# A change to a kernel

A Trainium2 kernel in Tile. Each change is traced through the code before it is run; then its result is given, and at the end why.

## The inputs

From the reference program:

~~~python
D_MODEL = 2048
BATCH = 1
SEQ = 256
DEPTH = 1
CHUNK = 64
SB_HEADS = 8
SB_HEAD_DIM = 128
SB_WIDTH = SB_HEADS * SB_HEAD_DIM
Q_BLOCK = 128
SGU_GROUPS = 8
SGU_GROUP_DIM = 128
SGU_WIDTH = SGU_GROUPS * SGU_GROUP_DIM
SGU_BLOCK = 128
N_BRANCHES = 2
IN_COLS = 3 * SB_WIDTH + 2 * SGU_WIDTH + N_BRANCHES * D_MODEL
N_GROUPS = 4
EXPERTS_PER_GROUP = 8
N_EXPERTS = N_GROUPS * EXPERTS_PER_GROUP
TOP_K_INNER = 2
D_EXPERT = 512
EXPERT_BLOCK = 128
LN_EPS = 1e-5
DEEPNORM_ALPHA = (2.0 * DEPTH) ** 0.25
DEEPNORM_BETA = (8.0 * DEPTH) ** -0.25
kernel_name = "chunk_causal_hybrid_sb_sgu_hmoe_deepnorm"
_drawn_inputs = setup_inputs
def setup_inputs(seed: int = 0) -> dict:
    key = jax.random.key(seed)
    ks = jax.random.split(key, 24)
    f32 = jnp.float32
    d = D_MODEL
    def nrm(k, shape, scale):
        return jax.random.normal(k, shape, f32) * scale
    return {
        "x": nrm(ks[0], (BATCH, SEQ, d), 1.0),
        "c": nrm(ks[1], (BATCH, d), 1.0),
        "w_ada": nrm(ks[2], (DEPTH, d, 6 * d), d ** -0.5),
        "b_ada": nrm(ks[3], (DEPTH, 6 * d), 0.01),
        "w_in": nrm(ks[4], (DEPTH, d, IN_COLS), d ** -0.5),
        "sgu_w": nrm(ks[5], (DEPTH, SGU_GROUPS, SGU_BLOCK, SGU_BLOCK), 0.5 * SGU_BLOCK ** -0.5),
        "sgu_b": 1.0 + nrm(ks[6], (DEPTH, SGU_GROUPS, SGU_BLOCK), 0.02),
        "sgu_ln_g": 1.0 + nrm(ks[7], (DEPTH, SGU_WIDTH), 0.02),
        "sgu_ln_b": nrm(ks[8], (DEPTH, SGU_WIDTH), 0.02),
        "w_proj_a": nrm(ks[9], (DEPTH, SB_WIDTH, d), SB_WIDTH ** -0.5),
        "w_proj_b": nrm(ks[10], (DEPTH, SGU_WIDTH, d), SGU_WIDTH ** -0.5),
        "w_out": nrm(ks[11], (DEPTH, d, d), DEEPNORM_BETA * d ** -0.5),
        "ln1_g": 1.0 + nrm(ks[12], (DEPTH, d), 0.02),
        "ln1_b": nrm(ks[13], (DEPTH, d), 0.02),
        "w_group": nrm(ks[14], (DEPTH, d, N_GROUPS), d ** -0.5),
        "b_group": nrm(ks[15], (DEPTH, N_GROUPS), 0.01),
        "w_router": nrm(ks[16], (DEPTH, d, N_EXPERTS), d ** -0.5),
        "b_router": nrm(ks[17], (DEPTH, N_EXPERTS), 0.01),
        "w_gate": nrm(ks[18], (DEPTH, N_EXPERTS, d, D_EXPERT), d ** -0.5),
        "w_up": nrm(ks[19], (DEPTH, N_EXPERTS, d, D_EXPERT), d ** -0.5),
        "w_down": nrm(ks[20], (DEPTH, N_EXPERTS, D_EXPERT, d), DEEPNORM_BETA * D_EXPERT ** -0.5),
        "ln2_g": 1.0 + nrm(ks[21], (DEPTH, d), 0.02),
        "ln2_b": nrm(ks[22], (DEPTH, d), 0.02),
    }
def setup_inputs(seed=0):
    import zlib
    import numpy as np
    out = dict(_drawn_inputs(seed))
    spreads = {}
    factors = {'b_ada': 4.654,
     'sgu_b': 8.0,
     'sgu_ln_g': 36.078,
     'sgu_ln_b': 36.112,
     'b_group': 64.0,
     'b_router': 19.984,
     'ln2_g': 7.489,
     'ln2_b': 7.803}
    for name, (base, spread) in spreads.items():
        noise = np.random.default_rng([zlib.crc32(name.encode()), seed]).standard_normal(out[name].shape)
        drawn = base * np.exp(spread * noise) if base else spread * noise
        out[name] = __import__('jax').numpy.asarray(drawn.astype(out[name].dtype))
    for name, factor in factors.items():
        out[name] = (out[name] * factor).astype(out[name].dtype)
    return out
~~~

## The kernel

This version passes the check below. Parts that the changes do not touch are left out, as marked.

~~~python
import math
from contextlib import ExitStack
import concourse.bass as bass
import concourse.tile as tile
from concourse import mybir
from concourse._compat import with_exitstack
F32 = mybir.dt.float32
F32R = mybir.dt.float32r
I32 = mybir.dt.int32
AF = mybir.ActivationFunctionType
ALU = mybir.AluOpType
AX = mybir.AxisListType
D = 2048
KT = 16
NT = 2
T = 256
H = 8
G = 8
NE = 32
EPS = 1e-5
ALPHA = 2.0 ** 0.25
FAR = 1000.0
NST = 4
NW = 6
# ... lines 25 to 36 left out
def trunk_kernel(ctx, tc, x, c_t, w_ada1, w_ada2, b_ada, b_adac, w_in, sgu_wt, sgu_b, sgu_ln, w_pr, w_o, w_r, b_r,
                 w_gu, w_down, ln1_c, ln1_g, ln1_b, ln2_g, ln2_b, out):
    nc = tc.nc
    E = mybir.EngineType
    ctx.enter_context(tc.manual_schedule(engines={E.SP, E.Pool}))
    cp = ctx.enter_context(tc.tile_pool(name="consts", bufs=1))
    wk = ctx.enter_context(tc.tile_pool(name="work", bufs=1))
    ps = ctx.enter_context(tc.tile_pool(name="psum", bufs=1, space=bass.MemoryType.PSUM))
    V, S, P, TE = nc.vector, nc.scalar, nc.gpsimd, nc.tensor
    def m8(name, dt=F32):
        return wk.tile([128, D], dt, name=name, tag="m8", bufs=NM8)
    def w8(name, dt=F32):
        return wk.tile([128, D], dt, name=name, tag="w", bufs=NW)
    def k4(name, dt=F32):
        return wk.tile([128, 1024], dt, name=name, tag="k4", bufs=1)
    def k2(name, dt=F32):
        return wk.tile([128, 512], dt, name=name, tag="k2", bufs=4)
    def k1(name, dt=F32):
        return wk.tile([128, 256], dt, name=name, tag="k1", bufs=5)
    def pa(name):
        return ps.tile([128, 512], F32, name=name, tag="pa", bufs=4)
    def pb(name):
        return ps.tile([128, 512], F32, name=name, tag="pb", bufs=4)
    def blocks(t, n=4):
        return [t[:, 512 * i:512 * (i + 1)] for i in range(n)]
    def row_bcast(v):
        return bass.AP(tensor=v.tensor, offset=v.offset, ap=[[0, 128], [1, D]])
    ring = [cp.tile([128, D], F32, name=f"ring{i}") for i in range(NST)]
    at = [0]
    def chunk(src, cond=None):
        t = ring[at[0] % len(ring)]
        at[0] += 1
        dst = t if len(src.shape) == 2 else t.rearrange("p (a b) -> p a b", a=src.shape[1])
        if cond is None:
            nc.sync.dma_start(dst, src)
        else:
            nc.sync.dma_start(dst, src, cond=cond)
        return t
    cact = cp.tile([128, KT], F32, name="cact")
    S.dma_start(cact, c_t)
    bcol = cp.tile([128, 6 * KT], F32, name="bcol")
    S.dma_start(bcol, b_adac)
    brc = cp.tile([36, 1], F32, name="brc")
    S.dma_start(brc, b_r)
    lnc = cp.tile([128, 2, G], F32, name="lnc")
    S.dma_start(lnc, sgu_ln)
    wr = cp.tile([128, KT, 36], F32, name="wr")
    S.dma_start(wr, w_r)
    l1c = cp.tile([128, 3, KT], F32, name="l1c")
    S.dma_start(l1c[:, 0:2], ln1_c)
    ones = cp.tile([128, 128], F32, name="ones")
    V.memset(ones, 1.0)
    V.memset(l1c[:, 2:3], 1.0)
    before = cp.tile([128, 128], F32, name="before")
    P.affine_select(before, ones, [[1, 128]], ALU.is_gt, 0.0, base=0, channel_multiplier=-1)
    notbefore = cp.tile([128, 128], F32, name="notbefore")
    V.tensor_scalar(notbefore, before, -1.0, 1.0, op0=ALU.mult, op1=ALU.add)
    ident = cp.tile([128, 128], F32, name="ident")
    P.affine_select(ident, ones, [[1, 128]], ALU.is_equal, 0.0, base=0, channel_multiplier=-1)
    quart = cp.tile([128, 1], F32, name="quart")
    V.memset(quart, 0.0)
    for r in range(4):
        V.memset(quart[32 * r:32 * r + 1], 1.0)
    eps = cp.tile([128, 1], F32, name="eps")
    V.memset(eps, EPS)
    desc = cp.tile([128, 8], F32, name="desc")
    P.iota(desc, pattern=[[-1, 8]], base=8, channel_multiplier=0, allow_small_or_imprecise_dtypes=True)
    slotc = cp.tile([128, 11], F32, name="slotc")
    V.memset(slotc, -1.0)
    for r in range(4):
        P.iota(slotc[32 * r:32 * r + 32, 0:1], pattern=[[0, 1]], base=0, channel_multiplier=1,
               allow_small_or_imprecise_dtypes=True)
    for h in range(2):
        P.iota(slotc[64 * h:64 * h + 64, 1 + h:9:2], pattern=[[64, 4]], base=32, channel_multiplier=1,
# ... lines 111 to 116 stand in the diff
    V.tensor_scalar(bcol[:, 4 * KT:5 * KT], bcol[:, 4 * KT:5 * KT], 1.0, None, op0=ALU.add)
    def stats(parts, name):
        st = wk.tile([128, 4, 6], F32, name=f"st_{name}", tag="st", bufs=4)
        for i, p in enumerate(parts):
            V.bn_stats(st[:, i], p)
        return moments(st, len(parts), name)
    def moments(st, n, name):
        mv = wk.tile([128, 4], F32, name=f"mv_{name}", tag="mv", bufs=4)
        V.bn_aggr(mv[:, 0:2], st[:, :n])
        S.activation(mv[:, 3:4], mv[:, 1:2], AF.Sqrt, bias=eps)
        V.reciprocal(mv[:, 2:3], mv[:, 3:4])
        return mv
    nT = [m8(f"nT{i}") for i in range(2)]
    def turn_x():
        X = []
        for n in range(NT):
            t = m8(f"x{n}")
            nc.sync.dma_start(t, x[n * 128:(n + 1) * 128])
            X.append(t)
        for n in range(NT):
            mv = stats(blocks(X[n]), f"x{n}")
            V.tensor_scalar(X[n], X[n], mv[:, 0:1], mv[:, 2:3], op0=ALU.subtract, op1=ALU.mult)
        for kp in range(8):
            pt = pb(f"pt{kp}")
            for k in range(2):
                for n in range(NT):
                    TE.transpose(pt[:, k * 256 + n * 128:k * 256 + (n + 1) * 128],
                                 X[n][:, (2 * kp + k) * 128:(2 * kp + k + 1) * 128], ident)
            S.copy(nT[kp // 4][:, (kp % 4) * 512:(kp % 4 + 1) * 512], pt)
    def split(w):
        wh, wl = w8("wh", F32R), w8("wl", F32R)
        S.copy(wh, w)
        V.tensor_sub(wl, w, wh)
        return wh, wl
    def split_out(dh, dl, src):
        S.copy(dh, src)
        V.tensor_sub(dl, src, dh)
    def mm3(acc, lh, ll, rh, rl, first, last):
        TE.matmul(acc, lh, rh, start=first, stop=False)
        TE.matmul(acc, lh, rl, start=False, stop=False)
        TE.matmul(acc, ll, rh, start=False, stop=last)
    big = wk.tile([128, KT * SLOTS], F32R, name="hT", tag="big", bufs=1)
    hh, hl = big[:, :2 * D], big[:, 2 * D:4 * D]
    def hT(part, kt, c0=0, c1=256):
        return part[:, kt * 256 + c0:kt * 256 + c1]
    w_at = [0]
    def in_chunk():
        i = w_at[0]
        w_at[0] += 1
        return split(chunk(w_in[i]))
    def row_part(accs, parts, kts, w, c0, first, last):
        wh, wl = parts
        for k, kt in enumerate(kts):
            s = slice(k * w + c0, k * w + c0 + 512)
            for n in range(NT):
                mm3(accs[n], hT(hh, kt, n * 128, n * 128 + 128), hT(hl, kt, n * 128, n * 128 + 128),
                    wh[:, s], wl[:, s], first and k == 0, last and kt == kts[-1])
    def col_part(accs, parts, kts, w, c0):
        wh, wl = parts
        for t in range(4):
            for k, kt in enumerate(kts):
                s = slice(k * w + c0 + t * 128, k * w + c0 + (t + 1) * 128)
                mm3(accs[t // 2][:, (t % 2) * 256:(t % 2 + 1) * 256], wh[:, s], wl[:, s], hT(hh, kt), hT(hl, kt),
                    k == 0, kt == kts[-1])
    def col_tile(name, parts=None):
        wh, wl = parts or in_chunk()
        acc = pa(name)[:, :256]
        for kt in range(KT):
            s = slice(kt * 128, (kt + 1) * 128)
            mm3(acc, wh[:, s], wl[:, s], hT(hh, kt), hT(hl, kt), kt == 0, kt == KT - 1)
        return acc
    cols = {n: cp.tile([128, KT], F32, name=n) for n in ("sh1", "sc1", "sh2", "sc2")}
    def ada_part(v, src, k0, wd):
        pg = pb(f"pg{v}")
        comp = k2(f"comp{v}")[:, :wd]
        for i, a in enumerate(src):
            w = chunk(a)
            for k in range(D // wd):
                kt = D // wd * i + k
                col, ws = csg[:, kt:kt + 1], w[:, wd * k:wd * (k + 1)]
                if v == 1:
                    j = kt % 4
                    TE.matmul(pg[32 * j:32 * j + 32, :wd], col.to_broadcast([128, 32]), ws, start=kt < 4, stop=kt >= 12)
                elif kt == 0:
                    V.tensor_scalar(comp, ws, col, None, op0=ALU.mult)
                else:
                    V.scalar_tensor_tensor(comp, ws, col, comp, op0=ALU.mult, op1=ALU.add)
            if i < len(src) - 1:
                yield
        nb = wd // 128
        if v == 1:
            S.copy(comp, pg[:, :wd])
            pg = pb("pcols")
        for b in range(nb):
            TE.matmul(pg[:, b:b + 1], comp[:, b * 128:(b + 1) * 128], quart if v == 1 else ones[:, 0:1],
                      start=True, stop=True)
        V.tensor_add(cols["sc1" if v == 1 else "sh1"][:, k0:k0 + nb], pg[:, 0:nb],
                     bcol[:, v * KT + k0:v * KT + k0 + nb])
# ... lines 215 to 223 left out
    sva = [[pa(f"sv{g}{n}") for n in range(NT)] for g in range(2)]
    def park(dst, acc, first):
        if first:
            S.copy(dst, acc)
        else:
            V.tensor_add(dst, dst, acc)
    def in_stage(kts):
        w = D // len(kts)
        first, last = kts[0] == 0, kts[-1] == KT - 1
# ... lines 233 to 236 left out
        for dst in (None, sut, qT, kT_, vtv):
            for g in range(2):
                c0 = g * 512 % w
# ... lines 240 to 253 left out
    gate1, gate2 = [None], [None]
# ... lines 255 to 293 left out
    def grow(extra):
        nonlocal ring
        r = at[0] % len(ring)
        ring = ring[r:] + ring[:r] + extra
        at[0] = 0
    def shrink(gone):
        nonlocal ring
        r = at[0] % len(ring)
        ring = [t for t in ring[r:] + ring[:r] if not any(t is g for g in gone)]
        at[0] = 0
# ... lines 304 to 308 left out
    for kts, ahead, pace in (((0, 1), ada_half(1), PACE0), ((2, 3), ada_stage(1), PACE2),
                             (range(4, 8), ada_stage(2), PACE1), (range(8, 12), ada_stage(3), PACE3)):
# ... lines 311 to 317 left out
    nc.sync.dma_start(bsg, bass.AP(tensor=sgu_b.tensor, offset=sgu_b.offset, ap=[[0, 128], [1, 1024]]))
    last = in_stage(range(12, 16))
# ... lines 320 to 338 left out
    for n in range(NT):
        mv = stats(blocks(svv[:, n], 2), f"sv{n}")
# ... lines 341 to 408 left out
    heads.enter_context(tc.manual_schedule(engines={E.PE, E.Activation, E.DVE}))
# ... lines 410 to 413 left out
    for b in range(4):
# ... lines 415 to 424 left out
        S.copy(kept[2 * b + 1], acc)
# ... lines 426 to 435 left out
    def mT(part, kt, c0=0, c1=256):
        return part[kt // 8][:, (kt % 8) * 256 + c0:(kt % 8) * 256 + c1]
    for i in range(KT):
# ... lines 439 to 446 left out
        wh, wl = split(chunk(w_pr[i]))
        for b, (oh, ol, sg) in enumerate(((oah, oal, sa), (obh, obl, sb))):
            acc = pa(f"pr{i}{b}")[:, :256]
            for k in range(8):
                s = slice((b * 8 + k) * 128, (b * 8 + k + 1) * 128)
                t = slice(k * 256, (k + 1) * 256)
                mm3(acc, wh[:, s], wl[:, s], oh[:, t], ol[:, t], k == 0, k == 7)
            V.tensor_mul(sg, sg, acc)
        P.tensor_add(sa, sa, sb)
        split_out(mT(mh, i), mT(ml, i), sa)
        ada_step(ADAM[i])
    big = wk.tile([128, KT * SLOTS], F32, name="tl", tag="big", bufs=1)
    t_ = [big[:, n * D:(n + 1) * D] for n in range(NT)]
    l1g, l1b = big[:, 2 * D:3 * D], big[:, 3 * D:4 * D]
    for n in range(NT):
        S.dma_start(t_[n], x[n * 128:(n + 1) * 128])
    S.dma_start(l1g, row_bcast(ln1_g))
    S.dma_start(l1b, row_bcast(ln1_b))
    g1 = m8("g1")
    for j in range(4):
        pe = pb("pe")
        TE.matmul(pe, ident[32 * j:32 * j + 32, 32 * j:32 * j + 1].to_broadcast([32, 128]),
                  gate1[0][32 * j:32 * j + 32, :], start=True, stop=True)
        S.copy(g1[:, j * 512:(j + 1) * 512], pe)
    dummy = cp.tile([128, 1], F32, name="dummy")
    st1 = [wk.tile([128, 4, 6], F32, name=f"st_t{n}", tag="st", bufs=4) for n in range(NT)]
    def residual(g, n, acc):
        s = slice(g * 512, (g + 1) * 512)
        y = k2("yt")
        V.tensor_mul(y, acc, g1[:, s])
        V.scalar_tensor_tensor(t_[n][:, s], t_[n][:, s], ALPHA, y, op0=ALU.mult, op1=ALU.add)
        V.bn_stats(st1[n][:, g], t_[n][:, s])
    plT = pb("plT")[:36, :256]
    def turn(kp):
        pt = pb(f"ptr{kp}")
        for k in range(2):
            for n in range(NT):
                TE.transpose(pt[:, k * 256 + n * 128:k * 256 + (n + 1) * 128],
                             t_[n][:, (2 * kp + k) * 128:(2 * kp + k + 1) * 128], ident)
        tT = k2("tT")
        S.copy(tT, pt)
        return tT
    def route(kp, tT):
        for k in range(2):
            kt = 2 * kp + k
            TE.matmul(plT, wr[:, kt], tT[:, k * 256:(k + 1) * 256], start=kt == 0, stop=kt == KT - 1)
    c4 = cp.tile([36, 4], F32, name="c4")
    rowc = cp.tile([128, 4, 36], F32, name="rowc")
    def fold_shift():
        pr0 = pb("pr0")
        for kt in range(KT):
            TE.matmul(pr0[:36, 0:1], wr[:, kt], cols["sh2"][:, kt:kt + 1], start=kt == 0, stop=kt == KT - 1)
        V.tensor_add(c4[:, 3:4], pr0[:36, 0:1], brc)
        V.tensor_mul(wr, wr, cols["sc2"][:, :, None].to_broadcast([128, KT, 36]))
    def fold_scale():
        pr1 = pb("pr1")
        for kt in range(KT):
            TE.matmul(pr1[:36, 0:3], wr[:, kt], l1c[:, :, kt], start=kt == 0, stop=kt == KT - 1)
        V.tensor_copy(c4[:, 0:3], pr1[:36, 0:3])
        V.tensor_mul(wr, wr, l1c[:, 1, :, None].to_broadcast([128, KT, 36]))
    def fold_rows():
        prc = pb("prc")
        for i in range(4):
            TE.transpose(prc[:, i * 64:i * 64 + 36], c4[:, i:i + 1].to_broadcast([36, 128]), ident[:36, :36])
        V.tensor_copy(rowc, prc[:, :256].rearrange("p (i e) -> p i e", i=4)[:, :, :36])
    for g in range(4):
        accs = [pa(f"y{g}{n}") for n in range(NT)]
        for q in range(4):
            wh, wl = split(chunk(w_o[g * 4 + q]))
            for n in range(NT):
                for k in range(4):
                    kt = 4 * q + k
                    s = slice(k * 512, (k + 1) * 512)
# ... lines 520 to 522 left out
            if g < 2 and q in (1, 3):
                (fold_shift, fold_scale, fold_rows, int)[2 * g + q // 2]()
        if g < 3:
            for n in range(NT):
                residual(g, n, accs[n])
        if g == 2:
            S.activation(dummy, st1[1][:, 2, 0:1], AF.Sqrt, bias=eps, scale=0.0)
        if g > 0:
            for kp in (2 * g - 2, 2 * g - 1):
                route(kp, turn(kp))
    ctx.enter_context(tc.manual_schedule(engines={E.PE, E.Activation, E.DVE}))
    xa = [w8(f"xa{n}") for n in range(NT)]
    nh = [m8(f"nh{n}", F32R) for n in range(NT)]
    nl = [m8(f"nl{n}", F32R) for n in range(NT)]
    nst = at[0] % NST
    ring = ring[nst:] + ring[:nst]
    ring += [w8(f"ringw{i}") for i in range(4)] + [m8(f"ringm{i}") for i in range(4)]
# ... lines 540 to 554 stand in the diff
        c = wk.tile([128, 8], F32, name=f"sc{n}", tag=f"sc{n}")
        V.scalar_tensor_tensor(xa[n], xa[n], mv[:, 2:3], l1b, op0=ALU.mult, op1=ALU.add, accum_out=c[:, 0:1])
        V.tensor_scalar(c[:, 1:2], c[:, 0:1], -1.0 / D, None, op0=ALU.mult)
        V.scalar_tensor_tensor(c[:, 6:7], mv[:, 0:1], -1.0, mv[:, 2:3], op0=ALU.mult, op1=ALU.mult)
        sc[n] = (mv, c)
    def norm_b(n):
        c = sc[n][1]
        S.activation(nh[n], xa[n], AF.Square, bias=c[:, 1:2], accum_out=c[:, 2:3])
        S.activation(c[:, 3:4], c[:, 2:3], AF.Sqrt, bias=eps, scale=1.0 / D)
    def norm_c(n):
        mv, c = sc[n]
        V.reciprocal(c[:, 4:5], c[:, 3:4])
        V.tensor_mul(c[:, 5:6], c[:, 1:2], c[:, 4:5])
    def normed(n, dst):
        c = sc[n][1]
        S.activation(dst, xa[n], AF.Identity, bias=c[:, 5:6], scale=c[:, 4:5])
    def part(n):
        mv, c = sc[n]
        V.scalar_tensor_tensor(tmp[:, n], rowc[:, 1], c[:, 6:7], rowc[:, 0], op0=ALU.mult, op1=ALU.add)
        V.scalar_tensor_tensor(tmp[:, n], rowc[:, 2], c[:, 1:2], tmp[:, n], op0=ALU.mult, op1=ALU.add)
        V.scalar_tensor_tensor(lg[:, n], pl[:, n * 64:n * 64 + 36], mv[:, 2:3], tmp[:, n], op0=ALU.mult, op1=ALU.add)
    def rt(shape, name):
        return wk.tile([128] + shape, F32, name=name, tag=name)
    lg = rt([NT, 36], "lg")
    pp = rt([2, NT, NE], "pp")
    rw = rt([2, NT, NE], "rw")
    tmp = pp.rearrange("p a n e -> p (a n e)")[:, :NT * 36].rearrange("p (n e) -> p n e", n=NT)
    residual(3, 0, accs[0])
    mvs = [moments(st1[0], 4, "t0")]
    residual(3, 1, accs[1])
    mvs.append(moments(st1[1], 4, "t1"))
# ... lines 586 to 591 left out
    S.copy(lT[:36], plT)
    pl = pb("pl")
    for n in range(NT):
        TE.transpose(pl[:, n * 64:n * 64 + 36], lT[:36, n * 128:(n + 1) * 128], ident[:36, :36])
    ioslot = k2("ioslot")
    P.iota(ioslot, pattern=[[1, 512]], base=0, channel_multiplier=0, allow_small_or_imprecise_dtypes=True)
# ... lines 598 to 603 left out
    c = sc[0][1]
    V.tensor_scalar(t_[0], xa[0], c[:, 1:2], c[:, 4:5], op0=ALU.add, op1=ALU.mult)
# ... lines 606 to 609 left out
    for n in range(NT):
        P.tensor_sub(nl[n], t_[n], nh[n])
    for n in range(NT):
        V.scalar_tensor_tensor(lg[:, n], lg[:, n], sc[n][1][:, 4:5], rowc[:, 3], op0=ALU.mult, op1=ALU.add)
    eh = rt([3, NE], "eh")
    V.memset(eh[:, 2:3], 0.0)
    def first_max(vals, w, name):
        m = rt([NT, 1], name + "m")
        V.tensor_reduce(m, vals, axis=AX.X, op=ALU.max)
        oh = rt([NT, w], name + "o")
        V.tensor_tensor(oh, vals, m.to_broadcast([128, NT, w]), op=ALU.is_equal)
        V.tensor_mul(oh, oh, desc[:, None, :w].to_broadcast([128, NT, w]))
        f = rt([NT, 1], name + "f")
        V.tensor_reduce(f, oh, axis=AX.X, op=ALU.max)
        V.tensor_tensor(oh, oh, f.to_broadcast([128, NT, w]), op=ALU.is_equal)
# ... lines 625 to 627 left out
    gob = go[:, :, :, None].to_broadcast([128, NT, 4, 8])
    el = rw[:, 0].rearrange("p n (g e) -> p n g e", g=4)
    V.tensor_mul(el, lg[:, :, 4:36].rearrange("p n (g e) -> p n g e", g=4), gob)
    ig = rt([NT, 8], "ig")
    V.tensor_reduce(ig, el.rearrange("p n g e -> p n e g"), axis=AX.X, op=ALU.add)
    m1, o1 = first_max(ig, 8, "e1")
    ig2 = rt([NT, 8], "ig2")
    V.scalar_tensor_tensor(ig2, o1, -1e30, ig, op0=ALU.mult, op1=ALU.add)
    m2, o2 = first_max(ig2, 8, "e2")
    ee = rt([2, NT, NE], "ee")
    for k, o in ((0, o1), (1, o2)):
        V.tensor_tensor(ee[:, k].rearrange("p n (g e) -> p n g e", g=4), gob,
                        o[:, :, None, :].to_broadcast([128, NT, 4, 8]), op=ALU.mult)
    V.tensor_add(eh[:, 0:2], ee[:, 0], ee[:, 1])
    pcn = pb("pcn")[:NE, :128]
    for n in range(NT):
        TE.matmul(pcn, eh[:, n], ones, start=n == 0, stop=n == NT - 1)
    cntT = k1("cntT")[:NE, :128]
    V.tensor_copy(cntT, pcn)
    pk = pb("pk")
    TE.matmul(pk[:, :96], before, eh.rearrange("p a e -> p (a e)"), start=True, stop=False, skip_group_check=True)
    TE.matmul(pk[:, 32:64], ones, eh[:, 0], start=False, stop=False, skip_group_check=True)
    TE.matmul(pk[:, :96], cntT, before[:NE, None, :NE].to_broadcast([NE, 3, NE]), start=False, stop=True,
              skip_group_check=True)
    for n in range(NT):
        TE.matmul(pk[:, 96:128], ones, eh[:, n], start=n == 0, stop=n == NT - 1, skip_group_check=True)
    ge = rt([NT, 4], "ge")
    V.tensor_tensor(ge, gl, gm.to_broadcast([128, NT, 4]), op=ALU.subtract)
    S.activation(ge, ge, AF.Exp)
    w2 = rt([NT, 1], "w2")
    V.tensor_sub(w2, m2, m1)
    S.activation(w2, w2, AF.Exp)
    for n in range(NT):
        S.activation(xa[n], xa[n], AF.Copy, scale=ALPHA)
    pos = pk[:, :64].rearrange("p (n e) -> p n e", n=NT)
    for k in range(2):
        V.tensor_mul(pp[:, k], ee[:, k], pos)
    p2 = rt([2, NT], "p2")
    V.tensor_reduce(p2, pp, axis=AX.X, op=ALU.add)
    hot = k4("hot", F32R)
    for n in range(NT):
        ht = k2("ht")
# ... lines 670 to 684 stand in the diff
        pg = pb("pgat")
        s = slice(kt * 128, (kt + 1) * 128)
        for n in range(NT):
            TE.matmul(pg, nh[n][:, s], hot[:, n * 512:(n + 1) * 512], start=n == 0, stop=False)
            TE.matmul(pg, nl[n][:, s], hot[:, n * 512:(n + 1) * 512], start=False, stop=n == NT - 1)
        if kt % 2:
            V.tensor_scalar(xs[:, kt, :512], pg, cols["sc2"][:, kt:kt + 1], cols["sh2"][:, kt:kt + 1], op0=ALU.mult,
                            op1=ALU.add)
# ... lines 693 to 698 stand in the diff
        V.tensor_reduce(pg_, ge, axis=AX.X, op=ALU.add)
        V.reciprocal(pg_, pg_)
        w1 = rt([NT, 1], "w1")
        V.tensor_scalar(w1, w2, 1.0, None, op0=ALU.add)
        V.reciprocal(w1, w1)
        V.tensor_mul(w1, w1, pg_)
        V.tensor_mul(w2, w2, w1)
        V.tensor_mul(pp[:, 0], ee[:, 0], w1.to_broadcast([128, NT, NE]))
        V.tensor_mul(pp[:, 1], ee[:, 1], w2.to_broadcast([128, NT, NE]))
        V.tensor_add(rw[:, 1], pp[:, 0], pp[:, 1])
        far = rt([NT, NE], "far")
        V.tensor_scalar(far, eh[:, 0:2], -FAR, FAR, op0=ALU.mult, op1=ALU.add)
        V.tensor_tensor(far, far, first[:, None, :].to_broadcast([128, NT, NE]), op=ALU.subtract)
        V.tensor_tensor(rw[:, 0], pos, far, op=ALU.add)
    def weights_turned():
        prt = pb("prt")
# ... lines 715 to 721 stand in the diff
    ring[8:8] = [m8(f"ringl{i}") for i in range(2)]
    at[0] = 0
    def gate2_halves():
        for b in range(2):
            for h in range(2):
                j = 2 * b + h
                for r in range(2):
                    S.copy(g64[64 * h + 32 * r:64 * h + 32 * r + 32, b], gate2[0][32 * j:32 * j + 32, :])
    P.memset(y4, 0.0)
    xw = k4("xw").rearrange("p (k s) -> p k s", k=KT)
    def slot_rows(psl, col, sl=None):
        sl = k1("sl") if sl is None else sl
        V.tensor_scalar(sl, psl[:, :256], slotc[:, col:col + 1], None, op0=ALU.is_equal)
        V.tensor_mul(sl, sl, psl[:, 256:])
        return sl
    def add_rows(sl, y, done=None):
        for n in range(NT):
            for j in range(4):
                po = pb("po")
                TE.matmul(po, sl(j)[:, n * 128:(n + 1) * 128], y(j), start=True, stop=True)
                s = xa[n][:, 512 * j:512 * (j + 1)]
# ... lines 743 to 749 stand in the diff
            pn = pa("pgun")
        for c in range(8):
            w = gu[c].rearrange("p (k a f) -> p k a f", k=2, a=2)
            if before_c:
                before_c(c)
            for k in range(2):
                kt = 2 * c + k
                st, sp = kt == 0, kt == KT - 1
                if narrow:
                    for j in range(4):
                        TE.matmul(pn[32 * j:32 * j + 32, :256].rearrange("p (a f) -> p a f", a=2), narrow[0][:, kt],
                                  w[:, k, :, 128 * j:128 * (j + 1)], start=st, stop=sp)
                if wide:
                    for j in range(2):
                        TE.matmul(pw[64 * j:64 * j + 64, :].rearrange("p (a f) -> p a f", a=2), xw[:, kt],
                                  w[:, k, :, 256 * j:256 * (j + 1)], start=st, stop=sp)
        def act(p, w):
            sg, hb, hbT = [own[0][:, 256 * i:256 * (i + 1)] for i in range(3)] if own else \
                (k1("sg"), k1("hb"), k1("hbT"))
            S.activation(sg[:, :w], p[:, :w], AF.Silu)
            V.tensor_mul(hb[:, :w], sg[:, :w], p[:, w:2 * w])
            pt = pa("ptr")
            for i in range(w // 128):
                TE.transpose(pt[:, i * 128:(i + 1) * 128], hb[:, i * 128:(i + 1) * 128], ident)
            S.copy(hbT[:, :w], pt[:, :w])
# ... lines 775 to 798 stand in the diff
                             gate2[0][32 * n:32 * n + 32, :])
        if wide:
            ys = []
            for b in range(2):
                y = own[1][:, 512 * b:512 * (b + 1)] if own else k2("yw")
                V.tensor_mul(y, pdw[b], g64[:, b])
                ys.append(y)
# ... lines 806 to 821 stand in the diff
        if rep == 128:
            lhs = lhs.to_broadcast([32, 128])
        else:
            t = k1("selt")[:32, :128]
            V.tensor_copy(t.rearrange("p (e s) -> p e s", s=rep), lhs[:, :, None].to_broadcast([32, c1 - c0, rep]))
            lhs = t
        TE.matmul(psl, lhs, rwT[:32], start=True, stop=True)
        return psl
    def rows0(c):
        if c == 0:
            gather(0)
            gather(1)
        if c < 7:
            gather(2 * c + 2)
            gather(2 * c + 3)
        if c == 2:
            weights()
# ... lines 839 to 845 stand in the diff
            V.tensor_copy(xw, xs[:, :, bass.ds(f + off, 64)])
            expert(t[:8], t[8:], None, (rows, 1 + 2 * i), own=own)
        with tc.If(vm > 96):
            v0 = nc.values_load(cnt[:1, 0:1], min_val=0, max_val=T)
            with tc.If(v0 > 32):
                for t, src in zip(r, sources(0)):
                    nc.sync.dma_start(t, src)
                rest(0, r, lambda: sel_rows(0, 1, 128), 0)
            with tc.For_i(0, NE, 1) as e:
                ve = nc.values_load(cnt[:1, bass.ds(e, 1)], min_val=0, max_val=T)
                with tc.If(ve > 96):
                    for t, src in zip(r, sources(bass.ds(e, 1))):
                        nc.sync.dma_start(t, src.rearrange("a p c -> (a p) c"))
                    rc = wk.tile([128, 2, NT], F32, name="rc", tag="rc")
                    V.tensor_copy(rc, rw[:, :, :, bass.ds(e, 1)].rearrange("p a n e -> p a (n e)"))
                    def rows():
                        psl = pb("pslf")
                        for n in range(NT):
                            for a in range(2):
                                TE.transpose(psl[:, a * 256 + n * 128:a * 256 + (n + 1) * 128],
                                             rc[:, a, n:n + 1].to_broadcast([128, 128]), ident)
                        return psl
                    rest(e, r, rows, 1)
                    with tc.If(ve > 160):
# ... lines 870 to 960 stand in the diff
        return np.asarray(i[name])
    w = a("w_in")[0]
    def turned(c0, n):
        return w[:, c0:c0 + n * 128].reshape(16, 128, n, 128).transpose(2, 1, 0, 3).reshape(n, 128, 2048)
    def rows(m, c0, n):
        return m[:, c0:c0 + n * 512].reshape(4, 4, 128, n, 512).transpose(3, 0, 2, 1, 4).reshape(n * 4, 128, 2048)
    ga, gb = turned(5120, 16), turned(7168, 16)
    begin = np.stack([w[:512, c:c + 1024].reshape(2, 2, 128, 1024).transpose(0, 2, 1, 3)
                      for c in (4096, 3072, 0, 1024, 2048)], 1)
    first = np.stack([rows(w, c, 1) for c in (4096, 4608, 3072, 3584, 0, 512, 1024, 1536, 2048, 2560)], 1)[1:]
    w_in = np.concatenate([begin.reshape(10, 128, 2048), first.reshape(30, 128, 2048), np.stack([ga, gb], 1).reshape(32, 128, 2048)])
    pr = np.stack([a("w_proj_a")[0], a("w_proj_b")[0]])
    pr = pr.reshape(2, 8, 128, 16, 128).transpose(3, 2, 0, 1, 4).reshape(16, 128, 2048)
    w_r = np.concatenate([a("w_group")[0], a("w_router")[0]], 1).reshape(16, 128, 36).transpose(1, 0, 2)
    gu = np.stack([a("w_gate")[0], a("w_up")[0]], 2)
    gu = gu.reshape(32, 8, 2, 128, 2, 512).transpose(0, 1, 3, 2, 4, 5).reshape(32, 8, 128, 2048)
    wa = a("w_ada")[0]
# ... lines 978 to 981 left out
    arrays = dict(
        x=a("x")[0], c_t=a("c")[0].reshape(16, 128).T, w_ada1=wa1, w_ada2=wa2, b_ada=a("b_ada")[0],
        b_adac=a("b_ada")[0].reshape(96, 128).T, w_in=w_in,
# ... lines 985 to 987 left out
        b_r=np.concatenate([a("b_group")[0], a("b_router")[0]])[:, None], w_gu=gu, w_down=a("w_down")[0],
        ln1_c=np.stack([a("ln1_b")[0].reshape(16, 128), a("ln1_g")[0].reshape(16, 128)]).transpose(2, 0, 1),
        ln1_g=a("ln1_g")[0], ln1_b=a("ln1_b")[0], ln2_g=a("ln2_g")[0], ln2_b=a("ln2_b")[0])
# ... lines 991 to 1003 left out
~~~

## The check

Each version is built for the chip and then run in the instruction-level simulator with its race detector on. The run must end, and the outputs must be finite and agree with the reference within bounds. A version can fail by a data race, a semaphore race, a deadlock, NaN or inf, wrong values, a read of memory that it has not written, or a refusal by the build. The simulator fills memory that was never written with NaN and refuses most reads of bytes that still belong to an earlier tile. Tile gives a tile its slot at its first write; tiles of one tag take their slots in the order in which the code first writes them, while other ready work may be reordered; a deadlock over slots is found when the kernel is built.

## Change 1, to the kernel above

~~~diff
--- before.py
+++ after.py
@@ -111,6 +111,17 @@
                allow_small_or_imprecise_dtypes=True)
         P.iota(slotc[64 * h:64 * h + 64, 9 + h:10 + h], pattern=[[0, 1]], base=0, channel_multiplier=1,
                allow_small_or_imprecise_dtypes=True)
+    place = cp.tile([32, NE], F32, name="place")
+    V.memset(place[:, 0:1], NE - 1.0)
+    for c0, c1, st, base in ((1, 17, 2, 8), (2, 18, 2, 0), (17, 32, 1, 16)):
+        P.iota(place[:, c0:c1:st], pattern=[[1, (c1 - c0) // st]], base=base, channel_multiplier=0,
+               allow_small_or_imprecise_dtypes=True)
+    erow = cp.tile([32, NE], F32, name="erow")
+    P.iota(erow, pattern=[[1, NE]], base=0, channel_multiplier=0, allow_small_or_imprecise_dtypes=True)
+    ecol = cp.tile([32, 2], F32, name="ecol")
+    P.iota(ecol, pattern=[[0, 2]], base=0, channel_multiplier=1, allow_small_or_imprecise_dtypes=True)
+    V.memset(erow[:, 0:1], 1e6)
+    V.memset(ecol[0:1, 1:2], 1e6)
     csg = cp.tile([128, KT], F32, name="csg")
     S.activation(csg, cact, AF.Silu)
     V.tensor_scalar(bcol[:, KT:2 * KT], bcol[:, KT:2 * KT], 1.0, None, op0=ALU.add)
@@ -540,15 +551,15 @@
     at[0] = 0
     def sources(e):
         return [w_gu[e, c] for c in range(8)] + [w_down[e, j * 128:(j + 1) * 128] for j in range(4)]
-    def load(e, cond=None, new=(), ending=False):
-        src = sources(e)
-        if ending:
-            src[8:] = [w_down[e].rearrange("(j p) c -> p j c", p=128)[:, :, 512 * n:512 * (n + 1)] for n in range(4)]
+    def load(src, cond=None, new=()):
         t = [chunk(a, None if c in new else cond) for c, a in enumerate(src)]
         return t[:8], t[8:]
-    def some(e):
-        return nc.sync.value_load(cnt[:1, e:e + 1], min_val=0, max_val=T) > 0
-    first_weights = load(0)
+    def some(i):
+        return nc.sync.value_load(cnt[:1, CS + i:CS + i + 1], min_val=0, max_val=T) > 0
+    def load_place(i):
+        e = nc.sync.value_load(cnt[:1, ES + i:ES + i + 1], min_val=0, max_val=NE - 1)
+        return load([a.rearrange("a p c -> (a p) c") for a in sources(bass.ds(e, 1))], some(i), (8, 9) if i == 1 else ())
+    first_weights = load(sources(0))
     sc = [None, None]
     def norm_a(n, mv):
         V.scalar_tensor_tensor(xa[n], t_[n], mv[:, 0:1], l1g, op0=ALU.subtract, op1=ALU.mult)
@@ -670,15 +681,30 @@
         V.tensor_scalar(ht, ioslot, p2[:, 0, n:n + 1], None, op0=ALU.is_equal)
         V.scalar_tensor_tensor(hot[:, n * 512:(n + 1) * 512], ioslot, p2[:, 1, n:n + 1], ht, op0=ALU.is_equal,
                                op1=ALU.add)
-    cnt = cp.tile([128, 2 * NE + 1], I32, name="cnt")
+    cnt = cp.tile([128, 5 * NE + 1], I32, name="cnt")
+    CS, FS, ES = 2 * NE + 1, 3 * NE + 1, 4 * NE + 1
     V.tensor_copy(cnt[:, :NE], pk[:, 96:128])
-    V.tensor_copy(cnt[:, NE + 1:], pk[:, 64:96])
+    V.tensor_copy(cnt[:, NE + 1:CS], pk[:, 64:96])
     first = rt([NE], "first")
     V.tensor_copy(first, pk[:, 64:96])
     mc = rt([1], "mc")
     V.tensor_reduce(mc, pk[:, 96:128], axis=AX.X, op=ALU.max)
     V.scalar_tensor_tensor(mc, pk[:, 96:97], 64.0, mc, op0=ALU.add, op1=ALU.max)
     V.tensor_copy(cnt[:, NE:NE + 1], mc)
+    kr, kc = bcol[:32, :NE], bcol[:32, NE:NE + 4]
+    srt = notbefore[:32].rearrange("p (a e) -> p a e", a=4)
+    V.scalar_tensor_tensor(kr, pk[:NE, 96:128], float(NE), erow, op0=ALU.mult, op1=ALU.subtract)
+    V.scalar_tensor_tensor(kc[:, 0:1], cntT[:, 0:1], float(NE), ecol[:, 1:2], op0=ALU.mult, op1=ALU.subtract)
+    V.tensor_tensor(srt[:, 0], pk[:NE, 64:96], ident[:NE, :NE], op=ALU.mult)
+    V.tensor_scalar(kr, kr, kc[:, 0:1], None, op0=ALU.is_gt)
+    V.tensor_reduce(kc[:, 2:3], srt[:, 0], axis=AX.X, op=ALU.add)
+    V.tensor_reduce(kc[:, 1:2], kr, axis=AX.X, op=ALU.add)
+    for j, v in ((1, kc[:, 2:3]), (0, cntT[:, 0:1]), (2, ecol[:, 0:1])):
+        V.tensor_scalar(srt[:, j], place, kc[:, 1:2], v, op0=ALU.is_equal, op1=ALU.mult)
+    V.tensor_scalar(srt[:, 3], place, kc[:, 1:2], None, op0=ALU.is_equal)
+    psrt = pb("psrt")
+    TE.matmul(psrt[:, :96], ones[:NE], srt[:, 0:3].rearrange("p a e -> p (a e)"), start=True, stop=True)
+    V.tensor_copy(cnt[:, CS:], psrt[:, :96])
     xs = wk.tile([128, KT, SLOTS], F32, name="xs", tag="big", bufs=1)
     P.memset(xs[:, :, 512:], 0.0)
     def gather(kt):
@@ -693,6 +719,7 @@
         else:
             S.activation(xs[:, kt, :512], pg, AF.Identity, bias=cols["sh2"][:, kt:kt + 1],
                          scale=cols["sc2"][:, kt:kt + 1])
+    rwe = k2("rwe")
     rwT = k2("rwT")
     def weights():
         pg_ = rt([NT, 1], "pgrp")
@@ -715,7 +742,10 @@
         for a in range(2):
             for n in range(NT):
                 TE.transpose(prt[:32, a * 256 + n * 128:a * 256 + (n + 1) * 128], rw[:, a, n], ident)
-        V.tensor_copy(rwT[:32], prt[:32, :])
+        V.tensor_copy(rwe[:32], prt[:32, :])
+        pro = pb("pro")
+        TE.matmul(pro[:32], srt[:, 3], rwe[:32], start=True, stop=True)
+        V.tensor_copy(rwT[:32], pro[:32, :])
     misc, y4 = m8("misc"), m8("y4")
     g64 = misc[:, :1024].rearrange("p (b c) -> p b c", b=2)
     xnb = [misc[:, 1024 + 512 * i:1536 + 512 * i].rearrange("p (k s) -> p k s", k=KT) for i in range(2)]
@@ -743,7 +773,7 @@
                 V.tensor_add(s, s, po)
                 if done:
                     done(n, j, s)
-    def expert(gu, dn, narrow=None, wide=None, before_c=None, own=None, ending=None):
+    def expert(gu, dn, narrow=None, wide=None, before_c=None, own=None):
         if wide:
             pw = pa("pguw")
         if narrow:
@@ -775,24 +805,21 @@
             return hbT
         if narrow:
             hn = act(pn, 128)
-            if not ending:
-                pdn = pa("pdn")
+            pdn = pa("pdn")
         if wide:
             hw = act(pw, 256)
             pdw = [pa(f"pdw{b}") for b in range(2)]
-        if ending:
-            S.activation(dummy, eps, AF.Sqrt)
         def down(j, n):
-            return dn[n][:, 512 * j:512 * (j + 1)] if ending else dn[j][:, 512 * n:512 * (n + 1)]
+            return dn[j][:, 512 * n:512 * (n + 1)]
         for j in range(4):
-            if narrow and not ending:
+            if narrow:
                 for n in range(4):
                     TE.matmul(pdn[32 * n:32 * n + 32, :], hn[:, 32 * j:32 * j + 32], down(j, n), start=j == 0, stop=j == 3)
             if wide:
                 l = hw[:, (j % 2) * 128 + 64 * (j // 2):(j % 2) * 128 + 64 * (j // 2) + 64]
                 for n in range(4):
                     TE.matmul(pdw[n // 2][64 * (n % 2):64 * (n % 2) + 64, :], l, down(j, n), start=j == 0, stop=j == 3)
-        if narrow and not ending:
+        if narrow:
             el = narrow[1]
             for n in range(4):
                 V.tensor_mul(y4[32 * el:32 * el + 32, 512 * n:512 * (n + 1)], pdn[32 * n:32 * n + 32, :],
@@ -806,16 +833,6 @@
             psl = wide[0]()
             sl = [slot_rows(psl, wide[1] + h, own and own[0][:, 1024 + 256 * h:1280 + 256 * h]) for h in range(2)]
             add_rows(lambda j: sl[j % 2], lambda j: ys[j // 2])
-        if ending:
-            for n in range(5):
-                if n < 4:
-                    pdn = pa("pdn")
-                    for j in range(4):
-                        TE.matmul(pdn[32 * j:32 * j + 32, :], hn[:, 32 * j:32 * j + 32], down(j, n), start=True,
-                                  stop=True)
-                    ending[0](n, pdn)
-                if n > 0:
-                    ending[1](n - 1)
     def sel_rows(c0, c1, rep):
         psl = pb("psl")
         lhs = ident[:32, c0:c1]
@@ -839,7 +856,7 @@
         if c == 5:
             weights_turned()
     def leftovers(vm):
-        r, own = ring[1:], [ring[0], g2]
+        r, own = ring[2:], ring[:2]
         def rest(e, t, rows, i):
             off = 32 + 64 * i
             f = nc.vector.value_load(cnt[:1, bass.ds(e + NE + 1, 1)], min_val=0, max_val=512 - off - 1)
@@ -870,91 +887,89 @@
                         rest(e, r, rows, 2)
                         with tc.If(ve > 224):
                             rest(e, r, rows, 3)
-            for t, v in zip(l2, (ln2_g, ln2_b)):
-                nc.sync.dma_start(t, row_bcast(v))
             for n in range(NT):
                 for b in range(4):
-                    V.bn_stats(st2[n][:, b], xa[n][:, 512 * b:512 * (b + 1)])
+                    s = xa[n][:, 512 * b:512 * (b + 1)]
+                    V.tensor_reduce(s12[:, 0, n, b:b + 1], s, axis=AX.X, op=ALU.add)
+                    squares(n, b, s, pb("sq"))
     expert(*first_weights, (xs[:, :, :32], 0), before_c=rows0)
     gate2_halves()
-    order = list(range(NE))
-    order[30:] = [31, 30]
-    last = order[-1]
-    st2 = [wk.tile([128, 4, 6], F32, name=f"st_o{n}", tag="st", bufs=4) for n in range(NT)]
-    def end_rows(b, py):
-        c = slice(512 * b, 512 * (b + 1))
-        V.tensor_mul(y4[:, c], py, g2[:, c])
-    def end_sums(b):
-        c = slice(512 * b, 512 * (b + 1))
+    l2r = wr.rearrange("p k e -> p (k e)")[:8, :512]
+    S.dma_start(l2r[0:4], ln2_g.rearrange("(r c) -> r c", r=4))
+    S.dma_start(l2r[4:8], ln2_b.rearrange("(r c) -> r c", r=4))
+    s12 = bcol[:, 40:56].rearrange("p (a n b) -> p a n b", a=2, n=NT)
+    nsh = bcol[:, 56:58]
+    for n in range(NT):
+        V.tensor_scalar(nsh[:, n:n + 1], sc[n][1][:, 1:2], ALPHA, None, op0=ALU.mult)
+    def squares(n, b, s, to):
+        S.activation(to, s, AF.Square, bias=nsh[:, n:n + 1], accum_out=s12[:, 1, n, b:b + 1])
+    def add_four(q):
+        sl = slot_rows(sel_rows(4 * q, 4 * q + 4, 32), 0)
         for n in range(NT):
-            po = pb("po")
-            TE.matmul(po, sl_last[:, n * 128:(n + 1) * 128], y4[:, c], start=True, stop=True)
-            V.tensor_add(xa[n][:, c], xa[n][:, c], po)
-            V.bn_stats(st2[n][:, b], xa[n][:, c])
-    for i, e in enumerate(order):
-        q, el = e // 4, e % 4
-        if i > 0:
-            if i == NE - 3:
-                r = at[0] % len(ring)
-                ring = ring[r:] + ring[:r]
-                g2 = ring.pop(0)
-                at[0] = 0
-                for j in range(4):
-                    for r in range(4):
-                        S.copy(g2[32 * r:32 * r + 32, 512 * j:512 * (j + 1)], gate2[0][32 * j:32 * j + 32, :])
-            if i == NE - 1:
-                vm = nc.values_load(cnt[:1, NE:NE + 1], min_val=0, max_val=T + 64)
-            cond = ahead if i > 1 else some(e)
-            if i < NE - 1:
-                ahead = some(order[i + 1])
-            gu, dn = load(e, cond, (8, 9) if i == 1 else (), e == last)
-            f = nc.gpsimd.value_load(cnt[:1, NE + 1 + e:NE + 2 + e], min_val=0, max_val=512)
-            P.tensor_copy(xnb[i % 2], xs[:, :, bass.ds(f, 32)])
-            narrow = (xnb[i % 2], el)
-            v = nc.values_load(cnt[:1, e:e + 1], engines=(E.PE, E.Activation, E.DVE), min_val=0, max_val=T)
-            def rows_from(r):
-                f = nc.vector.value_load(cnt[:1, NE + 1 + e:NE + 2 + e], min_val=0, max_val=512 - r - 1)
-                V.tensor_copy(xw, xs[:, :, bass.ds(f + r, 64)])
-            def its_rows():
-                return sel_rows(e, e + 1, 128)
-            if e == last:
-                with tc.If(v > 32) as many:
-                    rows_from(32)
-                    expert(gu, dn, narrow, (its_rows, 1), ending=(end_rows, end_sums))
-                with many.Else():
-                    expert(gu, dn, narrow, ending=(end_rows, end_sums))
-            else:
-                with tc.If(v > 32) as many:
-                    with tc.If(v > 64) as most:
-                        rows_from(32)
-                        expert(gu, dn, narrow, (its_rows, 1))
-                    with most.Else():
-                        rows_from(0)
-                        V.memset(y4[32 * el:32 * el + 32], 0.0)
-                        expert(gu, dn, None, (its_rows, 9))
-                with many.Else():
-                    with tc.If(v > 0):
-                        expert(gu, dn, narrow)
-        if i % 4 == 3 and i < NE - 1 or i == NE - 2:
-            sl = slot_rows(sel_rows(4 * q, 4 * q + 4, 32), 0)
-            if i == NE - 2:
-                V.memset(sl[32 * (last % 4):32 * (last % 4) + 32], 0.0)
-                sl_last = slot_rows(sel_rows(last, last + 1, 128), 0)
-            add_rows(lambda j: sl, lambda j: y4[:, 512 * j:512 * (j + 1)])
-    cut = 1408
-    l2 = [chunk(row_bcast(ln2_g)), chunk(row_bcast(ln2_b))]
+            for b in range(4):
+                po = pb("po")
+                s = xa[n][:, 512 * b:512 * (b + 1)]
+                TE.matmul(po, sl[:, n * 128:(n + 1) * 128], y4[:, 512 * b:512 * (b + 1)], start=True, stop=True)
+                V.scalar_tensor_tensor(s, po, 1.0, s, op0=ALU.mult, op1=ALU.add, accum_out=s12[:, 0, n, b:b + 1])
+                squares(n, b, s, po)
+    for i in range(1, NE):
+        q, el = i // 4, i % 4
+        gu, dn = load_place(i)
+        f = nc.gpsimd.value_load(cnt[:1, FS + i:FS + i + 1], min_val=0, max_val=512)
+        P.tensor_copy(xnb[i % 2], xs[:, :, bass.ds(f, 32)])
+        narrow = (xnb[i % 2], el)
+        v = nc.values_load(cnt[:1, CS + i:CS + i + 1], engines=(E.PE, E.Activation, E.DVE), min_val=0, max_val=T)
+        if el == 0:
+            vq = v
+        def rows_from(r):
+            f = nc.vector.value_load(cnt[:1, FS + i:FS + i + 1], min_val=0, max_val=512 - r - 1)
+            V.tensor_copy(xw, xs[:, :, bass.ds(f + r, 64)])
+        def its_rows():
+            return sel_rows(i, i + 1, 128)
+        with tc.If(v > 32) as many:
+            with tc.If(v > 64) as most:
+                rows_from(32)
+                expert(gu, dn, narrow, (its_rows, 1))
+            with most.Else():
+                rows_from(0)
+                V.memset(y4[32 * el:32 * el + 32], 0.0)
+                expert(gu, dn, None, (its_rows, 9))
+        with many.Else():
+            with tc.If(v > 0):
+                expert(gu, dn, narrow)
+        if i == 3:
+            add_four(0)
+        elif el == 3:
+            with tc.If(vq > 0):
+                add_four(q)
+    vm = nc.values_load(cnt[:1, NE:NE + 1], min_val=0, max_val=T + 64)
+    S.activation(dummy, eps, AF.Sqrt)
     leftovers(vm)
-    mv = [moments(st2[n], 4, f"o{n}") for n in range(NT)]
-    for n in range(NT):
-        V.scalar_tensor_tensor(mv[n][:, 3:4], mv[n][:, 0:1], -1.0, mv[n][:, 2:3], op0=ALU.mult, op1=ALU.mult)
-    for n in range(NT):
-        for en, c0, c1 in ((V, 0, cut // 2), (P, cut, D), (V, cut // 2, cut)):
-            t = xa[n][:, c0:c1]
-            S.activation(t, t, AF.Identity, bias=mv[n][:, 3:4], scale=mv[n][:, 2:3])
-            en.tensor_mul(t, t, l2[0][:, c0:c1])
-            en.tensor_add(t, t, l2[1][:, c0:c1])
-        for c0, c1 in ((0, cut // 2), (cut // 2, cut), (cut, D)):
-            nc.sync.dma_start(out[n * 128:(n + 1) * 128, c0:c1], xa[n][:, c0:c1])
+    def l2_rows(pool, r):
+        p = [pool("l2") for b in range(4)]
+        for b in range(4):
+            TE.matmul(p[b], ident[:8, r + b:r + b + 1].to_broadcast([8, 128]), l2r, start=True, stop=True)
+        return p
+    l2g = l2_rows(pa, 0)
+    l2b = l2_rows(pb, 4)
+    m12 = bcol[:, 58:62].rearrange("p (a n) -> p a n", a=2)
+    V.tensor_reduce(m12, s12, axis=AX.X, op=ALU.add)
+    mv = bcol[:, 64:72].rearrange("p (a n) -> p a n", a=4)
+    V.scalar_tensor_tensor(mv[:, 1], m12[:, 0], 1.0 / D, nsh, op0=ALU.mult, op1=ALU.add)
+    V.tensor_scalar(mv[:, 0], m12[:, 0], 1.0 / D, None, op0=ALU.mult)
+    V.tensor_mul(mv[:, 1], mv[:, 1], mv[:, 1])
+    V.scalar_tensor_tensor(mv[:, 2], m12[:, 1], 1.0 / D, mv[:, 1], op0=ALU.mult, op1=ALU.subtract)
+    S.activation(mv[:, 3], mv[:, 2], AF.Sqrt, bias=eps)
+    for n in range(NT):
+        for b in range(4):
+            t = xa[n][:, 512 * b:512 * (b + 1)]
+            V.scalar_tensor_tensor(t, t, mv[:, 0, n:n + 1], l2g[b], op0=ALU.subtract, op1=ALU.mult)
+            if n == 0 and b == 0:
+                V.reciprocal(mv[:, 3], mv[:, 3])
+            V.scalar_tensor_tensor(t, t, mv[:, 3, n:n + 1], l2b[b], op0=ALU.mult, op1=ALU.add)
+            if b % 2:
+                nc.sync.dma_start(out[n * 128:(n + 1) * 128, 512 * b - 512:512 * (b + 1)],
+                                  xa[n][:, 512 * b - 512:512 * (b + 1)])
 def _lay(i):
     import numpy as np
     def a(name):
~~~

### Trace

1. Hunks, in order.
- H1: constants `place`, `erow` [32,32] and `ecol` [32,2], by Pool iota and DVE memset.
- H2: `load` takes a source list; `some` reads `cnt` at CS; `load_place` reads the expert id at ES.
- H3: `cnt` grows to 161 int32 columns; rank sort in `bcol[:32]` and `notbefore[:32]`; new `pb` tile `psrt`.
- H4: new `k2` tile `rwe`, named before `rwT`.
- H5: `prt` to `rwe`, matmul into `pb` tile `pro`, then `rwT`.
- H6 to H8: `ending` paths leave `expert`.
- H9: `leftovers` uses `ring[2:]`, `ring[:2]`.
- H10: sums in `bcol[:, 40:72]`, `l2r` in `wr`, loop over places, eight PSUM tiles `l2`, new final norm.

2. H1, `place`. Triple (1,17,2,8): columns 1,3,..,15, count 8, values 8..15. Triple (2,18,2,0): columns 2,..,16, count 8, values 0..7. Triple (17,32,1,16): columns 17..31, count 15, values 16..30. Column 0 is 31. All 32 columns are written and form a permutation. `ecol` is written whole, then `ecol[0,1]` becomes 1e6; all starts are partition 0.

3. H3, keys. `kr[p,e] = 32*count[e] - erow[e]` from `pk[:NE, 96:128]`, the `ones` matmul total. `kc[p,0] = 32*cntT[p,0] - ecol[p,1]`; `cntT[e,:]` holds the same count. Both keys agree. Expert 0 has at most 8192 - 1e6, so its rank is 31 and it lands at place 0, matching `load(sources(0))`. Equal counts differ by the index, so ranks 0..30 are distinct and descend by count. One PSUM input per instruction, SBUF inputs at partition 0: legal.

4. Aliases. Is `bcol` still needed at columns 0..35 or 40..71? The printed readers are in `ada_part` (`v * KT + k0`) and the +1 lines; `sc2` and `sh2` are complete by `fold_shift`. Lines 255 to 293 are left out. `notbefore[:32]` is overwritten; no printed line after H3 reads it except as `srt`. These are single-buffer tiles with tracked accesses.

5. `srt`. `srt[:,0]` first holds the diagonal of `pk[:NE,64:96]`; the third slab of `eh` is zero, so that is the exclusive prefix of counts. `kc[:,2]` takes its row sum before `srt[:,0]` is rewritten at j = 0. Slabs: 0 counts, 1 first slots, 2 ids, 3 one-hot [e, place]. The matmul with `ones[:NE]` (K = 32, M = 128, N = 96) fills 128 partitions. `cnt[:, CS:]` is 161 - 65 = 96 columns; CS = 65, FS = 97, ES = 129 match the slab order. `NE + 1:CS` is 32 columns.

6. Slots of `pb` (4). `pk` lives until `pos` is read in `weights()` at c = 2. `psrt` is freed by the `cnt` copy. Beside `pk`, three slots cycle among `psrt` and `pgat`. At c = 5, `prt` is released by the copy to `rwe`, and `pro` needs one slot more. No cycle forms.

7. Slots of `k2` (4). `rwe` is written before `rwT`, as named. `rwe` is released after the `pro` matmul; `rwT` persists. `ioslot` and `ht` end with `hot`. A wide branch then holds `rwT` and two `yw`: three of four. `pro[i,c] = sum_e srt3[e,i] * rwe[e,c]`, an fp32 one-hot product, gives rows by place; `srt[:,3]` was written in H3.

8. H2, ring. Printed additions give 4 + 4 + 4 = 12, then 14 after `ring[8:8]` with `at[0] = 0`. Place 1 takes ring 0..11; chunks 8 and 9 land on the two fresh `ringl` tiles and `new=(8, 9)` makes them unconditional. Place 2 takes 12, 13, 0..9; place 31 starts at 360 mod 14 = 10. Indices 12 and 13 were filled by the first load. `cond` and `v` read the same cell CS+i, so a skipped load pairs with skipped matmuls. Each trip uses two SP loads, and the id is bounded by NE - 1.

9. H9. `ring` is no longer rotated or popped: `r` has 12 tiles for 12 sources, `own` two [128,2048] tiles; `own[0]` is used to column 1536, `own[1]` to 1024. The old loop held 14 tiles less `g2`, 13, with `ring[1:]` = 12: consistent. `rest(0, ...)` uses `sel_rows(0,1,128)`, place 0 = expert 0. The `For_i` part reads `cnt[e]`, `cnt[e+33]` and `rw`, all in expert order and unchanged.

10. Skipping `add_four`. Group 0 always runs. Group 1 (places 4..7) holds ranks 1,10,2,11: leader rank 1 is the largest. Group 2: ranks 3,12,4,13. Group 3: 5,14,6,15. Group 4 (16..19): 7,16,17,18. Group 5: 19..22; group 7: 27..30. Every leader has the largest count, so `vq = 0` means the group is empty. For an empty place inside a live group, `y4` rows are stale but finite (`P.memset(y4, 0.0)` or earlier results), and its `rwT` position row is offset by FAR, so `sl` is zero there. `vq` is loaded on PE, Activation and DVE, the only engines `add_four` uses.

11. Sums. `V.scalar_tensor_tensor(s, po, 1.0, s, ..., accum_out=s12[:,0,n,b])` mirrors `norm_a`, whose accumulator is scaled by -1/D as a sum. `squares` writes `(s + nsh)^2` into `po` in fp32, legal for ScalarE, and its sum to `s12[:,1,n,b]`. Does the ScalarE write collide with the DVE read of `po`? The Trainium skill, "PSUM — Partial Sum Buffer", counts any two engines on one bank and quadrant as a collision; here the activation reads `s`, which that DVE instruction writes, so it waits for it. All 16 cells are written at `i == 3`, after `nsh`. Do wide branches leave the sums stale? Their `add_rows` change `xa` only when v > 32, so `vq > 0` and the group's `add_four` follows. The last executed `add_four` therefore sees final `xa`; `leftovers` recomputes both sums when it changes `xa`. This assumes each accumulator output overwrites its cell, as `c[:, 2:3]` in `norm_b` needs, being never initialised.

12. `l2r`. `wr` flattened has 576 columns; rows 0..3 get gain, 4..7 bias, after the last `route` read. `ident[:8, r+b]` broadcast to [8,128] selects row r+b; rhs starts at partition 0. Four `pa` and four `pb` tiles fill all 8 banks. No other PSUM tile lives: `pk` ended, `sq` tiles end inside the `If`, and the final section allocates no more.

13. Final norm. With u = x + nsh, `mv[:,1] = (mean + nsh)^2 = E[u]^2`, `mv[:,2] = E[u^2] - E[u]^2` = variance. `nsh` is -ALPHA times the mean of `xa`, so cancellation is small. Columns 40..55, 56..57, 58..61, 64..71 do not overlap. The reciprocal covers both n before the first use of `mv[:,3]`. Result: (t - mean)·g·rstd + b. Stores at b = 1, 3 cover columns 0..1023 and 1024..2047.

14. Removed blocks: `g2`, `st2`, `sl_last` and the `l2` chunks go with all their readers; `expert` no longer names `ending`. SBUF grows by about 0.65 KiB per partition; the total cannot be formed from the printed lines.

15. Weighing. No step reached a failure. The riskiest new access is the ScalarE write into `po` and `s12` under `tc.If(vq > 0)`; it is closed by the read of `s` and by the unconditional `add_four(0)`. What remains is SBUF room and hidden uses of `bcol`. The version should pass.

Verdict before the run: it passes the check (chance of passing: 66 in 100).

### Result

The version passed the check. It also gave the right result on a Trainium2 chip.

## Why change 1 passed

A near version deadlocked:

~~~text
DeadlockException: Deadlock detected!
Tile sq_10019 (needed by I-10008, BassTileConditionalBlock from kernel.py::943) is waiting for a slot of tag 'k2' of pool 'work' (bufs=4); only 2 of that tag's slots are held (by comp5_5548, rwT_6536), but this control-flow block can't start until as many are free as its body uses.
If the tiles on a line above must be live at the same time, raise bufs= for their tag or give some of them another tag.
  line 1015, in kernel: with tile.TileContext(nc) as tc:
~~~

From that version to this one:

~~~diff
--- before.py
+++ after.py
@@ -892,5 +892,5 @@
                     s = xa[n][:, 512 * b:512 * (b + 1)]
                     V.tensor_reduce(s12[:, 0, n, b:b + 1], s, axis=AX.X, op=ALU.add)
-                    squares(n, b, s)
+                    squares(n, b, s, pb("sq"))
     expert(*first_weights, (xs[:, :, :32], 0), before_c=rows0)
     gate2_halves()
@@ -902,6 +902,6 @@
     for n in range(NT):
         V.tensor_scalar(nsh[:, n:n + 1], sc[n][1][:, 1:2], ALPHA, None, op0=ALU.mult)
-    def squares(n, b, s):
-        S.activation(k2("sq"), s, AF.Square, bias=nsh[:, n:n + 1], accum_out=s12[:, 1, n, b:b + 1])
+    def squares(n, b, s, to):
+        S.activation(to, s, AF.Square, bias=nsh[:, n:n + 1], accum_out=s12[:, 1, n, b:b + 1])
     def add_four(q):
         sl = slot_rows(sel_rows(4 * q, 4 * q + 4, 32), 0)
@@ -912,5 +912,5 @@
                 TE.matmul(po, sl[:, n * 128:(n + 1) * 128], y4[:, 512 * b:512 * (b + 1)], start=True, stop=True)
                 V.scalar_tensor_tensor(s, po, 1.0, s, op0=ALU.mult, op1=ALU.add, accum_out=s12[:, 0, n, b:b + 1])
-                squares(n, b, s)
+                squares(n, b, s, po)
     for i in range(1, NE):
         q, el = i // 4, i % 4
~~~

The tightest place is the scratch output of `squares`: the Square activation needs a [128, 512] destination although only `accum_out=s12[:, 1, n, b:b + 1]` is wanted. The near version took it from `k2("sq")`, tag "k2" with `bufs=4`. What decided it comes from the message: in its words, this control-flow block can't start until as many of that tag's slots are free as its body uses. It names `comp5_5548` and `rwT_6536` as holding two of the four, so two are free, and the block waiting with `sq_10019` uses more. The message names the block by its line, `kernel.py::943`; counted from the diff's line numbers, that is `with tc.If(vq > 0):`, whose `add_four` asked for eight `sq` tiles (2 values of n, 4 of b). That deadlock arose while building, so no program existed.

This version passes `po` in `squares(n, b, s, po)` and `pb("sq")` in `leftovers`, so `squares` takes no "k2" slot. Inside blocks "k2" is left with the `k2("yw")` tiles, which also stand in the earlier kernel. The ScalarE write into `po` reads `s`, which the DVE instruction reading `po` writes, so the two engines are ordered on that bank. The chip run gave the right result.

The trace in hindsight. Steps 11 and 12 decided it: the write into `po` is ordered by `s`, and the PSUM tiles fit. Step 7 is false in "holds `rwT` and two `yw`: three of four": the near version's message shows `comp5_5548` also held, which makes four of four, with no spare. The trace never weighed the free slots at a block's entry, so it missed how tight "k2" was. Step 4 rested on left-out lines; step 11 on a guess that accumulator outputs overwrite. The pass and the chip run settle SBUF room, the `bcol` reuse and that guess for these inputs.

To carry over. When a change allocates a pool tile inside a `tc.If` body, count the slots of that tag held across the block by long-lived tiles, and compare the free ones with what the body uses.
